# A change to a kernel

A Trainium2 kernel in Tile. Each change is traced through the code before it is run; then its result is given, and at the end why.

## The inputs

From the reference program:

~~~python
D_MODEL = 1024
BATCH = 1
SEQ = 256
DEPTH = 4
CHUNK = 64
Q_BLOCK = 128
N_MIXERS = 3
MLA_HEADS = 16
QK_NOPE = 64
QK_ROPE = 32
V_HEAD = 64
Q_LORA = 384
KV_LORA = 256
ROPE_THETA = 10000.0
CONV_WIDTH = 31
POOL_WINDOWS = (2, 4, 8, 16)
POOL_GROUPS = len(POOL_WINDOWS)
D_FF = 4 * D_MODEL
NORM_EPS = 1e-6
NEG_INF = -1e30
kernel_name = "hybrid_mla_conformer_pool_trunk"
_first_inputs = setup_inputs
_narrow_inputs = setup_inputs
~~~

The reference program's inputs, by name, type and shape:

~~~text
x: float32 [1, 256, 1024]
c: float32 [1, 1024]
positions: int32 [1, 256]
ada_w: float32 [4, 1024, 6144]
ada_b: float32 [4, 6144]
norm_g: float32 [4, 4, 1024]
mla_w_dq: float32 [2, 1024, 384]
mla_q_norm_g: float32 [2, 384]
mla_w_uq: float32 [2, 384, 1536]
mla_w_dkv: float32 [2, 1024, 288]
mla_kv_norm_g: float32 [2, 256]
mla_w_ukv: float32 [2, 256, 2048]
mla_w_o: float32 [2, 1024, 1024]
conv_w_pw1: float32 [1, 1024, 2048]
conv_b_pw1: float32 [1, 2048]
conv_w_dw: float32 [1, 31, 1024]
conv_b_dw: float32 [1, 1024]
conv_ln_g: float32 [1, 1024]
conv_ln_b: float32 [1, 1024]
conv_w_pw2: float32 [1, 1024, 1024]
conv_b_pw2: float32 [1, 1024]
pool_w: float32 [1, 4, 256, 256]
pool_b: float32 [1, 4, 256]
pool_scale: float32 [1, 1024]
ffn_w1: float32 [4, 1024, 4096]
ffn_w2: float32 [4, 4096, 1024]
~~~

## The kernel

This version passes the check below. Parts that the changes do not touch are left out, as marked.

~~~python
import math
from contextlib import ExitStack
import numpy as np
import concourse.bass as bass
import concourse.tile as tile
from concourse import mybir
from concourse.masks import make_identity
from concourse._compat import with_exitstack
F32 = mybir.dt.float32
F32R = mybir.dt.float32r
I32 = mybir.dt.int32
BF16 = mybir.dt.bfloat16
AF = mybir.ActivationFunctionType
ALU = mybir.AluOpType
AX = mybir.AxisListType
PSUM = bass.MemoryType.PSUM
P = 128
D = 1024
S = 256
NT = S // P
KT = D // P
DEPTH = 4
HEADS = 16
NOPE = 64
ROPE = 32
VH = 64
QL = 384
KVL = 256
QKD = NOPE + ROPE
CHUNK = 64
CW = 31
EPS = 1e-6
NEG = -1e30
HG = 4
NG = HEADS // HG
NFC = 16
SCALE = 1.0 / math.sqrt(QKD)
NRAW = 5
NADA = 4
NHL = 6
MV = (2, 4, 6)
LATE = 1
GFREE = 2
CF = 14
@with_exitstack
def tile_trunk(ctx: ExitStack, tc: tile.TileContext, x, cT, pos, invf, ada_w, ada_bg,
# ... lines 47 to 50 left out
    V = nc.vector
    A = nc.scalar
    G = nc.gpsimd
    T = nc.tensor
    cp = ctx.enter_context(tc.tile_pool(name="cp", bufs=1))
    raws = ctx.enter_context(tc.tile_pool(name="raws", bufs=NRAW))
    araws = ctx.enter_context(tc.tile_pool(name="araws", bufs=NADA))
    his = ctx.enter_context(tc.tile_pool(name="his", bufs=NHL))
    los = ctx.enter_context(tc.tile_pool(name="los", bufs=NHL))
    act = ctx.enter_context(tc.tile_pool(name="act", bufs=1))
    tmp = ctx.enter_context(tc.tile_pool(name="tmp", bufs=2))
    sm = ctx.enter_context(tc.tile_pool(name="sm", bufs=4))
    ps = ctx.enter_context(tc.tile_pool(name="ps", bufs=1, space=PSUM))
    dr = ctx.enter_context(tc.tile_pool(name="dr", bufs=3, space=bass.MemoryType.DRAM))
    def bank(tag, name):
        return ps.tile([P, 512], F32, tag=tag, name=name, bufs={"y": 4, "h": 3, "ada": 1}[tag])
    ctx.enter_context(tc.manual_schedule(engines={mybir.EngineType.SP}))
    ct_in = cp.tile([P, KT], F32, name="ct_in")
    nc.sync.dma_start(ct_in, cT)
    cp.tile([P, 16], F32, name="align_c")
    xs = cp.tile([P, NT, D], F32, name="xs")
    pos_sb = cp.tile([P, NT], I32, name="pos_sb")
    bg = cp.tile([P, 2, 512], F32, name="bg")
    G.memset(bg, 0.0)
    ident = cp.tile([P, P], F32, name="ident")
    make_identity(nc, ident)
    mhalf = cp.tile([P, 1], F32, name="mhalf")
    G.memset(mhalf, -0.5)
    ones_c = cp.tile([P, 32], F32, name="ones_c")
    G.memset(ones_c, 1.0)
    ones_f = cp.tile([P, P], F32, name="ones_f")
    G.memset(ones_f, 1.0)
    pick = cp.tile([40, 8], F32R, name="pick")
# ... lines 84 to 86 left out
    sh_cols = cp.tile([P, 40], F32, name="sh_cols")
    G.memset(sh_cols, 0.0)
    ones_r = cp.tile([1, P], F32R, name="ones_r")
    V.tensor_copy(ones_r, ones_f[0:1])
    c_act = cp.tile([P, KT, 32], F32, name="c_act")
    A.activation(c_act, ct_in.unsqueeze(2).to_broadcast([P, KT, 32]), AF.Silu)
    sm.tile([P, 40], F32, tag="align_s", name="align_s", bufs=1)
    HALF = (slice(0, 512), slice(512, 1024))
    def rsqrt_eps(*ms, eng=None):
        v = sm.tile([P, 1], F32, tag="v", name="v")
        if len(ms) == 1:
            G.tensor_scalar(v, ms[0], EPS, None, ALU.add)
        elif eng is V:
            line("dve", V.tensor_scalar(v, ms[0], ms[1], EPS, ALU.add, ALU.add))
        else:
            G.tensor_scalar(v, ms[0], ms[1], EPS, ALU.add, ALU.add)
        r = sm.tile([P, 1], F32, tag="r", name="r")
        gate["pow"] = G.tensor_tensor(r, v, mhalf, op=ALU.pow)
        return r
    last = {}
    def line(eng, ins):
        if eng in last:
            nosync(ins, last[eng])
        last[eng] = ins
        return ins
    def sq(src, n, acc):
        junk = tmp.tile([P, 512], BF16, tag="junk", name="junk", bufs=1)
        return A.activation(junk[:, :src.shape[-1]], src, AF.Square, scale=1.0 / math.sqrt(n),
                            accum_out=acc)
    gate = {"act": None, "dve": None, "pool": None, "pe": None, "free": 0}
    def nosync(ins, behind):
        tc.add_manual_dep(ins.ins, behind.ins.name,
                          mybir.DependencyInfo(mybir.DependencyClass.NoSync,
                                               mybir.DependencyReason.DATA),
                          reason="after the chain")
    def after(ins, eng):
        if gate[eng] is not None and -12 < gate["free"] <= 0:
            nosync(ins, gate[eng])
    fetched = {}
    def fetch(src):
        raw = raws.tile([P, D], F32, tag="raw", name="raw")[0:src.shape[0], 0:src.shape[1]]
        nc.sync.dma_start(raw, src)
        fetched[(src.tensor.name, src.offset)] = raw
    loaded = {}
    def load(src, pre=None, lined=False):
        key = (src.tensor.name, src.offset)
        if key in loaded:
            return loaded.pop(key)
        o = (slice(0, src.shape[0]), slice(0, src.shape[1]))
        if key not in fetched:
            fetch(src)
        raw = fetched.pop(key)
        if pre is not None:
            pre(raw)
        h = his.tile([P, D], F32R, tag="hi", name="hi")[o]
        l = los.tile([P, D], F32R, tag="lo", name="lo")[o]
        put = (lambda ins, eng: line(eng, ins)) if lined else after
        put(A.copy(h, raw), "act")
        put(V.tensor_tensor(l, raw, h.bitcast(F32), op=ALU.subtract), "dve")
        gate["free"] -= 1
        return h, l
# ... lines 148 to 150 left out
    units = []
    scope = [None]
    grp = {}
    def ada_fetch(n):
        for _ in range(n):
            if nfetched[0] == len(todo):
                return
            i, g, k = todo[nfetched[0]]
            nfetched[0] += 1
            raw = araws.tile([P, 2048], F32, tag="araw", name="araw")
            nc.sync.dma_start(raw, ada_w[i, g, k])
            units.append((i, g, k, raw))
            if k == 5:
                nc.sync.dma_start(bg[0:P:32], ada_bg[i, g])
    ALL = range(KT)
    def ada(n, vec=()):
        for _ in range(n):
            if not units:
                ada_fetch(1)
            if not units:
                return
            i, g, k, raw = units.pop(0)
            if k == 0:
                grp.clear()
            if k in vec:
                ck = c_act[:, k, 0:1]
                first = "acc" not in grp
                if first:
                    grp["acc"] = sum_tiles()
                for h, acc in enumerate(grp["acc"]):
                    sl = slice(D * h, D * h + D)
                    if first:
                        V.tensor_scalar(acc, raw[:, sl], ck, None, ALU.mult)
                    else:
                        V.scalar_tensor_tensor(acc, raw[:, sl], ck, acc,
                                               op0=ALU.mult, op1=ALU.add)
            else:
                ada_mm(c_act[:, k, :], [raw[:, D * h:D * h + D] for h in range(2)],
                       k == KT - 1 and "acc" not in grp)
            if k == KT - 1:
                ada_flush(True)
                row = act.tile([P, 512], F32, tag=f"row{g}", name=f"row{g}",
                               bufs=2 if g == 1 else 1)
                V.tensor_tensor(row, grp["pt"], bg[:, 0], op=ALU.add)
                if g == 1:
                    V.tensor_tensor(row, row, bg[:, 1], op=ALU.mult)
                else:
                    V.scalar_tensor_tensor(row[64:], row[64:], 1.0, bg[64:, 1],
                                           op0=ALU.add, op1=ALU.mult)
                rows[(i, g)] = row
    def sum_tiles():
        if scope[0] is None:
            return [tmp.tile([P, D], F32, tag="xa", name="acc") for _ in range(2)]
        t = scope[0].tile([P, 2 * D], F32, tag="acc", name="acc", bufs=1)
        return [t[:, 0:D], t[:, D:]]
    def ada_flush(stop=False):
        if "acc" in grp:
            ada_mm(ones_c, grp.pop("acc"), stop)
    def ada_mm(lhsT, raw, stop):
        first = "pt" not in grp
        if first:
            grp["pt"] = bank("ada", "adap")
        for j in range(4):
            mm = T.matmul(grp["pt"][32 * j:32 * j + 32, :], lhsT, raw[j // 2][:, HALF[j % 2]],
                          start=first, stop=stop)
            if gate["pe"] is not None:
                nosync(mm, gate["pe"])
        gate["ada"] = mm
    def first_unit(q, u, pt):
        raw = araws.tile([P, 2048], F32, tag="araw", name="araw")
        nc.sync.dma_start(raw, ada_w[0, 0, 2 * q + u])
        for k in range(4):
            T.matmul(pt[32 * k:32 * k + 32, :], c_act[:, 4 * u + k, :],
                     raw[:, 512 * k:512 * k + 512], start=(u == 0), stop=(u == 1))
    def first_cols(q, pt):
        row = tmp.tile([P, 512], F32, tag="v", name="row", bufs=3)
        V.tensor_copy(row, pt)
        b = bank("h", "cols")
        for n in range(4):
            gate["pe"] = T.matmul(b[:, n:n + 1], row[:, n * P:(n + 1) * P], sel,
                                  start=(n == 0), stop=(n == 3), skip_group_check=True)
        c4 = sm.tile([P, 4], F32, tag="c4", name="c4", bufs=2)
        V.tensor_tensor(c4, b[:, 0:4], bias4[:, q], op=ALU.add)
        V.tensor_tensor(c4[:, 2:4], c4[:, 2:4], gain4[:, q], op=ALU.mult)
        return c4
    bias4 = cp.tile([P, 4, 4], F32, name="bias4")
    gain4 = cp.tile([P, 4, 2], F32, name="gain4")
    sel = cp.tile([P, 1], F32, name="sel")
    def first_bias():
        V.tensor_reduce(sel, ident[:, 0:P:32], axis=AX.X, op=ALU.add)
        b = bank("h", "bgc")
        for a in range(2):
            for k in range(4):
                T.matmul(b[:, 16 * a + 4 * k:16 * a + 4 * k + 4], bg[:, a, k * P:(k + 1) * P],
                         ident[:, 0:P:32], start=(a == 0 and k == 0), stop=True,
                         skip_group_check=True)
        src = b[:, 0:32].rearrange("p (a g k t j) -> p a t j g k", a=2, g=2, k=2, t=2, j=2)
        dst = bias4.rearrange("p (j g) (t k) -> p t j g k", j=2, t=2)
        V.tensor_copy(dst[:, 0], src[:, 0, 0])
        V.tensor_scalar(dst[:, 1], src[:, 0, 1], 1.0, None, ALU.add)
        V.tensor_copy(gain4.rearrange("p (j g) k -> p j g k", j=2), src[:, 1, 1])
    bct = {}
    def spread(t, row, j):
        d = dr.tile([2, 512], F32, tag="row", name="rowd")
        ins = nc.gpsimd.dma_start(d, row[64 * j:64 * j + 64:32])
        if gate["pool"] is not None:
            nosync(ins, gate["pool"])
        nc.gpsimd.dma_start(t, d.rearrange("a n -> (a n)").unsqueeze(0).to_broadcast([P, D]))
    def bcast(tag, row, j):
        t = act.tile([P, D], F32, tag=f"bc_{tag}", name=f"bc_{tag}")
        spread(t, row, j)
        bct[tag] = t
    def prep(row):
        bcast("a", row, 1)
        bct["sh"] = row
    def shift_rows():
        row = bct["sh"]
        b = bank("h", "sh_ps")
        for k in range(4):
            T.matmul(b[:, 2 * k:2 * k + 2], row[:, k * P:(k + 1) * P], ident[:, 0:33:32],
                     start=(k == 0), stop=(k == 3), skip_group_check=True)
        for a in (0, 32):
            A.copy(sh_cols[:, a:a + 8].rearrange("p (j k) -> p j k", j=2),
                   b[:, 0:8].rearrange("p (k j) -> p j k", j=2))
        b2 = bank("h", "shT_ps")
        T.transpose(b2[0:40, 0:P], sh_cols, ident)
        st = act.tile([40, P], F32R, tag="shT", name="shT")
        shc = act.tile([P, 64], F32, tag="shc", name="shc", bufs=2)[:, 0:KT]
        A.copy(shc.rearrange("p (j k) -> p j k", j=2),
               b[:, 0:8].rearrange("p (k j) -> p j k", j=2))
        bct["shc"] = shc
        A.copy(st, b2[0:40, 0:P])
        V.tensor_tensor(st[32:40], b2[32:40, 0:P], st[32:40].bitcast(F32), op=ALU.subtract)
        bct["shT"] = st
    def cols(ms):
        return [ms[:, n:n + 1] for n in range(ms.shape[-1])]
    def squares(t):
        ms = sm.tile([P, 2], F32, tag="ms", name="ms")
        for n, sl in enumerate(HALF):
            line("act", sq(xs[:, t, sl], D, ms[:, n:n + 1]))
        return ms
    def scaled(t):
        xa = tmp.tile([P, D], F32, tag="xa", name="xa")
        for h in range(2):
            sl = slice(512 * h, 512 * h + 512)
            line("dve", V.tensor_tensor(xa[:, sl], xs[:, t, sl], bct["a"][:, sl], op=ALU.mult))
        return xa
    def shifts(h, tag):
        b = bank(tag, "hT_ps")
        T.matmul(b, bct["shT"], pick[:, 4 * h:4 * h + 4].unsqueeze(2).to_broadcast([40, 4, P]),
                 start=True, stop=False, skip_group_check=True)
        return b
    def transposed0(xa, r):
        dg = tmp.tile([P, P], F32, tag="dg", name="dg")
        line("act", A.activation(dg, ident, AF.Copy, scale=r))
        bs = []
        for h in range(2):
            b = shifts(h, "h")
            for k in range(4):
                kk = 4 * h + k
                T.matmul(b[:, k * P:(k + 1) * P], xa[:, kk * P:(kk + 1) * P], dg,
                         start=False, stop=True, skip_group_check=True)
            bs.append(b.rearrange("p (k t) -> p k t", k=4))
        return bs
    def transposed1(r, hi, lo):
        xa = tmp.tile([P, D], F32, tag="xa", name="xa")
        bks = []
        for ks in ((0, 1), (2, 3), (4, 5, 6, 7)):
            sl = slice(ks[0] * P, (ks[-1] + 1) * P)
            line("dve", V.scalar_tensor_tensor(xa[:, sl], xs[:, 1, sl], r, bct["a"][:, sl],
                                               op0=ALU.mult, op1=ALU.mult))
            for k in ks:
                if k in (0, 1, 2, 4):
                    b = bank("y", "hT_ps")
                    bks.append([])
                bk = b[:, (k % 4) * P:(k % 4 + 1) * P]
                gate["pe"] = T.transpose(bk, xa[:, k * P:(k + 1) * P], ident)
                bks[-1].append((bk, (slice(None), k, slice(P, S)), bct["shc"][:, k:k + 1]))
        for n, part in enumerate(bks):
            for bk, o, sh in part:
                gate["act"] = line("act", A.activation(hi[o], bk, AF.Identity, bias=sh))
            for bk, o, sh in part:
                gate["dve"] = line("dve", V.scalar_tensor_tensor(
                    lo[o], bk, sh, hi[o].bitcast(F32), op0=ALU.add, op1=ALU.subtract))
            if n == LATE:
                yield
    def planes():
        return [act.tile([P, KT, S], F32R, tag=f"hT_{p}", name=f"hT_{p}") for p in ("hi", "lo")]
    def start(hi, lo):
        def sums(t):
            ms = sm.tile([P, 2], F32, tag="ms", name="ms")
            for n in range(2):
                sq(xs[:, t, 512 * n:512 * n + 512], D, ms[:, n:n + 1])
            return rsqrt_eps(*cols(ms))
        def transposes(t):
            for kk in range(KT):
                line("pe", T.transpose(bs[kk // 2][:, (kk % 2) * S + t * P:(kk % 2) * S + t * P + P],
                                       xs[:, t, kk * P:(kk + 1) * P], ident))
        def root(t, r):
            dg = tmp.tile([P, P], F32, tag="dg", name="dg")
            A.activation(dg, ident, AF.Copy, scale=r)
            line("pe", T.matmul(rb[:, t * P:(t + 1) * P], ones_f, dg, start=(t == 0), stop=True,
                                skip_group_check=True))
        def down_weights(k):
            for src, w in ((w_dkv, KVL + ROPE), (w_dq, QL)):
                fetch(src[0].rearrange("p k n -> p (k n)")[:, w * k:w * (k + 2)])
        nc.sync.dma_start(xs[:, 0], x[0])
        nc.sync.dma_start(bg[0:P:32], ada_bg[0, 0])
        nc.sync.dma_start(xs[:, 1], x[1])
        bs = [bank("y", f"xT{q}") for q in range(4)]
        rs = []
        for t in range(NT):
            rs.append(sums(t))
            transposes(t)
        rb = bank("h", "rb")
        for t in range(NT):
            root(t, rs[t])
        rbs = tmp.tile([P, 512], F32, tag="v", name="rbs", bufs=3)
        A.copy(rbs[:, 0:S], rb[:, 0:S])
        first_bias()
        xnT = [tmp.tile([P, D], F32, tag="xa", name="xnT") for _ in range(2)]
        xnT = [xnT[q // 2][:, 512 * (q % 2):512 * (q % 2) + 512] for q in range(4)]
        for q in range(4):
            V.tensor_tensor(xnT[q].rearrange("p (k t) -> p k t", k=2),
                            bs[q].rearrange("p (k t) -> p k t", k=2),
                            rbs[:, 0:S].unsqueeze(1).to_broadcast([P, 2, S]), op=ALU.mult)
        gate["cols"] = []
        for q in range(4):
            pt = bank("ada" if q % 2 == 0 else "h", "adaf")
            first_unit(q, 0, pt)
            if q > 0:
# ... lines 382 to 385 left out
            c4 = first_cols(q, pt)
            gate["cols"].append(gate["pe"])
            v = tmp.tile([P, 512], F32, tag="v", name="hv", bufs=3)
            for k in range(2):
                kk = 2 * q + k
                sl = slice(S * k, S * k + S)
                line("act", A.activation(hi[:, kk], xnT[q][:, sl], AF.Identity,
                                         scale=c4[:, 2 + k:3 + k], bias=c4[:, k:k + 1]))
                line("dve", V.tensor_scalar(v[:, sl], xnT[q][:, sl], c4[:, 2 + k:3 + k],
                                            c4[:, k:k + 1], ALU.mult, ALU.add))
            for k in range(2):
                kk = 2 * q + k
                sl = slice(S * k, S * k + S)
                line("dve", V.tensor_tensor(lo[:, kk], v[:, sl], hi[:, kk].bitcast(F32),
                                            op=ALU.subtract))
        last.clear()
        ada_fetch(2)
        rope_tables()
        gate.update(act=None, dve=None)
    def small_loads():
        nc.sync.dma_start(qgs, q_g.rearrange("j p k -> p j k"))
        nc.sync.dma_start(kgs, kv_g.rearrange("j p k -> p j k"))
        for nm, src in (("b1", b_pw1), ("bd", b_dw), ("lg", ln_g), ("lb", ln_b)):
            nc.sync.dma_start(vecs[nm], src[0])
        nc.sync.dma_start(wd, w_dw[0])
    def y_squares(t, ys, n, ms):
        line("act", sq(ys[t][n], D, ms[:, n:n + 1]))
    def y_scaled(t, ys, h):
        v = tmp.tile([P, 512], F32, tag="v", name="v", bufs=3)
        line("dve", V.tensor_tensor(v, ys[t][h], bct["g"][:, HALF[h]], op=ALU.mult))
        return HALF[h], v
    def residual(t, vs, r):
        for sl, v in vs:
            line("dve", V.scalar_tensor_tensor(xs[:, t, sl], v, r, xs[:, t, sl],
                                               op0=ALU.mult, op1=ALU.add))
    def boundary(ys, units, planes=None, tokens=None):
        ada(units)
        last.clear()
        final = planes is None and tokens is None
        m0, m1 = [sm.tile([P, 2], F32, tag="msy", name="msy") for _ in range(NT)]
        y_squares(0, ys, 0, m0)
        y_squares(0, ys, 1, m0)
        v0 = [y_scaled(0, ys, h) for h in range(2)]
        residual(0, v0, rsqrt_eps(*cols(m0)))
        if final:
            nc.sync.dma_start(out[0], xs[:, 0])
        else:
            ms = squares(0)
            xa = scaled(0)
        y_squares(1, ys, 0, m1)
        if not final:
            r = rsqrt_eps(*cols(ms))
            if tokens is not None:
                tokens(xa, r)
            else:
                bs = transposed0(xa, r)
        v1 = [y_scaled(1, ys, 0)]
        y_squares(1, ys, 1, m1)
        r1 = rsqrt_eps(*cols(m1), eng=V)
        v1.append(y_scaled(1, ys, 1))
        if final:
            for v in v1:
                residual(1, [v], r1)
                nc.sync.dma_start(out[1, :, v[0]], xs[:, 1, v[0]])
            return
        residual(1, v1, r1)
        def fill0(h):
            o = (slice(None), slice(4 * h, 4 * h + 4), slice(0, P))
            line("act", A.copy(planes[0][o], bs[h]))
            line("dve", V.tensor_tensor(planes[1][o], bs[h], planes[0][o].bitcast(F32),
                                        op=ALU.subtract))
        if tokens is None:
            fill0(0)
        ms = squares(1)
        r = rsqrt_eps(*cols(ms), eng=V)
        if tokens is not None:
            tokens(scaled(1), r)
        else:
            rest = transposed1(r, *planes)
            next(rest)
            fill0(1)
            for _ in rest:
                pass
        gate["pool"] = gate["pow"]
        gate["free"] = GFREE
    def mm3(o, ah, al, bh, bl, start, stop, behind=None):
        mm = T.matmul(o, ah, bh, start=start, stop=False, skip_group_check=True)
        if behind is not None:
            nosync(mm, behind)
        T.matmul(o, ah, bl, start=False, stop=False, skip_group_check=True)
        return T.matmul(o, al, bh, start=False, stop=stop, skip_group_check=True)
    def colblock(src, hh, hl, name):
        parts = [load(src[p]) for p in range(2)]
        b = bank("h", name)
        for p, (wh, wl) in enumerate(parts):
            for k in range(4):
                kk = 4 * p + k
                for f in range(2):
                    s = slice(k * 256 + f * P, k * 256 + f * P + P)
                    mm3(b[:, 256 * f:256 * f + 256], wh[:, s], wl[:, s], hh[:, kk], hl[:, kk],
                        start=(kk == 0 and f == 0), stop=(kk == KT - 1))
        return b
    def rowblock(srcs, lh, ll, y, first, last, tiles_first=False):
        parts = [s_ if isinstance(s_, tuple) else load(s_) for s_ in srcs]
        ks = range(len(parts))
        if last:
            order = [(k, t, ns) for t in range(NT) for ns in HALF for k in ks]
        elif tiles_first:
            order = [(k, t, ns) for t in range(NT) for k in ks for ns in HALF]
        else:
            order = [(k, t, ns) for k in ks for t in range(NT) for ns in HALF]
        for k, t, ns in order:
            wh, wl = parts[k]
            ts = slice(t * P, (t + 1) * P)
            n = ns.start // 512
            mm = mm3(y[t][n][:, ns.start - 512 * n:ns.stop - 512 * n], lh[k][:, ts], ll[k][:, ts],
                     wh[:, ns], wl[:, ns], start=(first and k == 0), stop=(last and k == ks[-1]))
            if last:
                gate["pe"] = mm
    def y_banks():
        return [[bank("y", f"y{t}{n}") for n in range(2)] for t in range(NT)]
    def ffn(i, h, units, ahead, mid):
        hh, hl = h
        bcast("g", rows[(i, 1)], 1)
        y = None
        with tc.tile_pool(name=f"ffn{i}", bufs=3) as fp:
            scope[0] = fp
            pend = []
            for c in range(NFC):
                hb = colblock(w1[i, c], hh, hl, "h1")
                r = fp.tile([P, 512], F32, tag="r", name="r", bufs=2)
                A.activation(r, hb, AF.Relu)
                gh = fp.tile([P, 512], F32R, tag="gh", name="gh")
                A.activation(gh, r, AF.Square)
                V.tensor_tensor(r, r, r, op=ALU.mult)
                gl = fp.tile([P, 512], F32R, tag="gl", name="gl")
                gli = V.tensor_tensor(gl, r, gh.bitcast(F32), op=ALU.subtract)
                with tc.issue_after(gli.ins):
                    ada(units[c], vec=ALL)
                if c == CF:
                    ada_fetch(ahead)
                if c == NFC - 1:
                    ada_flush()
                    scope[0] = None
                if c == 12:
                    mid()
                pend.append((c, gh, gl))
                if len(pend) == 2 and c < NFC - 1:
                    if y is None:
                        y = y_banks()
                    cc, gh, gl = pend.pop(0)
                    rowblock([w2[i, 2 * cc + k] for k in range(2)], halves(gh), halves(gl), y,
                             cc == 0, False)
            rowblock([w2[i, 2 * cc + k] for cc in (NFC - 2, NFC - 1) for k in range(2)],
                     halves(pend[0][1]) + halves(pend[1][1]),
                     halves(pend[0][2]) + halves(pend[1][2]), y, False, True)
        return y
    def halves(g):
        return [g[:, 0:S], g[:, S:]]
    cs = cp.tile([P, NT, 2, 16], F32, name="cs")
    sn = cp.tile([P, NT, 2, 16], F32, name="sn")
    def rope_tables():
        nc.sync.dma_start(pos_sb, pos)
        fr = cp.tile([P, 16], F32, name="fr")
        nc.sync.dma_start(fr, invf.to_broadcast([P, 16]))
        pf = sm.tile([P, NT], F32, tag="pf", name="pf", bufs=1)
        V.tensor_copy(pf, pos_sb)
        ang = sm.tile([P, NT, 16], F32, tag="ang", name="ang", bufs=1)
# ... lines 554 to 556 left out
        kq = sm.tile([P, NT, 16], F32, tag="kq", name="kq", bufs=1)
        for mult in (2.0 ** 12, 1.0):
            full = 2.0 * math.pi * mult
            V.tensor_scalar(kq, ang, 1.0 / full, magic, ALU.mult, ALU.add)
            V.tensor_scalar(kq, kq, magic, None, ALU.subtract)
            rest = full
            for s in range(5):
                if s < 4:
                    q = 2.0 ** (math.floor(math.log2(rest)) - 6)
                    part = math.floor(rest / q) * q
                else:
                    part = rest
                rest -= part
                V.scalar_tensor_tensor(ang, kq, -part, ang, op0=ALU.mult, op1=ALU.add)
        lim = 3.1415925
        V.tensor_scalar(ang, ang, lim, -lim, ALU.min, ALU.max)
        A.activation(sn[:, :, 0], ang, AF.Sin)
        V.tensor_scalar(sn[:, :, 1], sn[:, :, 0], -1.0, None, ALU.mult)
        V.scalar_tensor_tensor(ang, ang, -1.0, ang, op0=ALU.mult, op1=ALU.max)
        V.tensor_scalar(ang, ang, -1.0, math.pi / 2, ALU.mult, ALU.add)
        A.activation(cs[:, :, 0], ang, AF.Sin)
        V.tensor_copy(cs[:, :, 1], cs[:, :, 0])
    def rope(t, src, dst, nh):
        def bc(tab):
            return tab[:, t].unsqueeze(1).to_broadcast([P, nh, 2, 16])
        X = src.rearrange("p h (a f) -> p h a f", a=2)
        w = nh * ROPE
        pool = sm if nh == 1 else tmp
        ab = pool.tile([P, 2 * w], F32, tag="ra" if nh == 1 else "xa", name="ra", bufs=2)
        a, b = [ab[:, w * n:w * n + w].rearrange("p (h a f) -> p h a f", h=nh, a=2)
                for n in range(2)]
        V.tensor_tensor(a, X, bc(cs), op=ALU.mult)
        V.tensor_tensor(b, X, bc(sn), op=ALU.mult)
        V.tensor_tensor(dst[:, :, 0:16], a[:, :, 0], b[:, :, 1], op=ALU.add)
        V.tensor_tensor(dst[:, :, 16:32], a[:, :, 1], b[:, :, 0], op=ALU.add)
    def mla(i, h, units, ahead):
        j = i // 3
        hh, hl = h
        vec = MV if i == 0 else ()
        with tc.tile_pool(name=f"mla{i}", bufs=1) as mp:
            qg, kg = qgs[:, j], kgs[:, j]
            kT = mp.tile([P, HG, S], F32, name="kT")
            qT = mp.tile([P, HG, S], F32, name="qT")
            ends = mp.tile([P, 2, NT, 128], F32, name="ends")[:, :, :, 0:QKD + 2]
# ... lines 601 to 604 left out
            qr = mp.tile([P, NT, HEADS, ROPE], F32, name="qr")
# ... lines 606 to 618 left out
            def stats(bs, rank):
                ms = sm.tile([P, 2], F32, tag="ms", name="ms")
                for t in range(NT):
                    line("act", sq(bs[t][:, :rank], rank, ms[:, t:t + 1]))
                v = sm.tile([P, 2], F32, tag="v2", name="v2", bufs=2)
                G.tensor_scalar(v, ms, EPS, None, ALU.add)
                r = sm.tile([P, 2], F32, tag="r2", name="r2", bufs=2)
                G.tensor_tensor(r, v, mhalf.to_broadcast([P, 2]), op=ALU.pow)
                return r
            def normed(bs, rank, r, nm, behind=None):
                pbs = [bank("h", f"{nm}T") for _ in range((rank + 255) // 256)]
                for t in range(NT):
                    cn = tmp.tile([P, D], F32, tag="xa", name="cn")
# ... lines 632 to 640 left out
            def gained(pts, gains, nm):
                hi = mp.tile([P, len(pts), S], F32R, name=f"{nm}_hi")
                lo = mp.tile([P, len(pts), S], F32R, name=f"{nm}_lo")
                for k, b in enumerate(pts):
                    line("act", A.activation(hi[:, k], b, AF.Copy, scale=gains[:, k:k + 1]))
                for k, b in enumerate(pts):
                    line("dve", V.scalar_tensor_tensor(lo[:, k], b, gains[:, k:k + 1],
                                                       hi[:, k].bitcast(F32),
                                                       op0=ALU.mult, op1=ALU.subtract))
                return hi, lo
# ... lines 651 to 671 left out
            def up_weights(g):
                fetch(w_ukv[j, g])
                fetch(w_uq[j, g])
            oh = act.tile([P, KT, S], F32R, tag="hT_hi", name="o_hi")
            ol = act.tile([P, KT, S], F32R, tag="hT_lo", name="o_lo")
            def last_rows():
                n = QKD + 2
                b = bank("h", "ends_ps")
                for w in range(2):
                    for t in range(NT):
                        c0 = w * S + t * P
                        T.transpose(b[0:n, c0:c0 + P], ends[:, w, t], ident)
                A.copy(qT[NOPE:n], b[NOPE:n, 0:S].unsqueeze(1).to_broadcast([n - NOPE, HG, S]))
                V.tensor_copy(kT[NOPE:n],
                              b[NOPE:n, S:].unsqueeze(1).to_broadcast([n - NOPE, HG, S]))
            def heads(dst, b):
                b = b.rearrange("p (f t) -> p f t", f=2)
                A.copy(dst[0:NOPE, 0:HG:2], b[0:NOPE])
                V.tensor_copy(dst[0:NOPE, 1:HG:2], b[NOPE:])
            def keys(g):
                v_ = mp.tile([P, NT, HG, VH], F32, tag="v", name="v_sb", bufs=2)
# ... lines 693 to 709 left out
            def query_rope():
                ws = [w_qr0, w_qr1]
                for t in range(NT):
                    b = bank("h", "qr_ps")
                    ts = slice(t * P, (t + 1) * P)
                    for k in range(3):
                        wh, wl = ws[k // 2]
                        c = slice(512 * (k % 2), 512 * (k % 2) + 512)
                        mm3(b, cqh[:, k, ts], cql[:, k, ts], wh[:, c], wl[:, c],
                            start=(k == 0), stop=(k == 2))
                    rope(t, b.rearrange("p (h d) -> p h d", h=HEADS), qr[:, t], HEADS)
# ... lines 721 to 738 left out
            def project(g):
                if g == 1:
                    ada(units[1], vec)
                v_ = keys(g)
                if g == 0:
                    last_rows()
                    query_rope()
                queries(g)
                return kT, qT, v_
            def scores(g, kT, qT, v_, tag="y"):
                n = QKD + 2
                p0 = mp.tile([P, HG, P], F32, tag="p0", name="p0")
                p1 = mp.tile([P, HG, S], F32, tag="p1", name="p1")
                mx = sm.tile([P, NT, HG], F32, tag="mx", name="mx")
                nm = sm.tile([P, NT, HG], F32, tag="nm", name="nm")
                su = sm.tile([P, NT, HG], F32, tag="su", name="su")
                rc = sm.tile([P, NT, HG], F32, tag="rc", name="rc")
# ... lines 756 to 774 left out
            def values(g, p0, p1, v_, tag="y"):
                ptA = mp.tile([P, HG, S], F32, tag="ptA", name="ptA")
                ptB = mp.tile([P, HG, P], F32, tag="p0", name="ptB")
# ... lines 778 to 798 left out
            def out_rows(g):
                rowblock([w_o[j, 2 * g + k] for k in range(2)],
                         [oh[:, 2 * g + k] for k in range(2)],
                         [ol[:, 2 * g + k] for k in range(2)], y, g == 0, False)
# ... lines 803 to 822 left out
    def conv(i, h, units, ahead):
        j = i // 3
        hh, hl = h
        with tc.tile_pool(name=f"conv{i}", bufs=1) as vp:
            scope[0] = vp
            i32 = vp.tile([P, 32], F32, name="i32")
# ... lines 829 to 832 left out
            up = [vp.tile([P, 288], F32, name=f"up{k}") for k in range(3)]
# ... lines 834 to 837 left out
            def taps(m, u4, dg, c0, w):
                b = bank("h", "dw_ps")
                for mm in range(8):
                    for q in range(4):
                        T.matmul(b[32 * q:32 * q + 32, 0:w], dg[:, mm, q, :],
                                 u4[:, q, mm + c0:mm + c0 + w], start=(mm == 0), stop=(mm == 7))
                uc = vp.tile([P, S], F32, tag="uc", name="uc", bufs=2)
                A.activation(uc[:, 0:w], b[:, 0:w], AF.Identity, bias=vecs["bd"][:, m:m + 1])
                for t in range(w // P):
                    T.transpose(ctok[c0 // P + t][m // 4][:, (m % 4) * P:(m % 4) * P + P],
                                uc[:, t * P:(t + 1) * P], ident)
            def diags(m):
                dg = vp.tile([P, 8, 4, 32], F32, tag="dg", name="dg", bufs=2)
                V.tensor_tensor(dg, wd[:, m].rearrange("p (a b) -> p a b", a=8).unsqueeze(3)
                                .to_broadcast([P, 8, 4, 32]),
                                i32.unsqueeze(1).unsqueeze(1).to_broadcast([P, 8, 4, 32]),
                                op=ALU.mult)
                return dg
            def spread_taps(m, ud):
                u4 = vp.tile([P, 4, 264], F32, tag="u4", name="u4", bufs=3)
                for jj in range(4):
                    nc.sync.dma_start(u4[32 * jj:32 * jj + 32],
                                      ud[:, :, 8 * jj:8 * jj + 264].rearrange("b r t -> r b t"))
                return m, u4
# ... lines 862 to 865 left out
            for m in range(KT):
# ... lines 867 to 870 left out
                sg = vp.tile([P, S], F32, tag="sg", name="sg", bufs=2)
# ... lines 872 to 875 left out
                ud = dr.tile([4, 32, 288], F32, tag="ud", name="ud")
# ... lines 877 to 889 left out
            nosync(A.activation(vp.tile([P, 1], F32, name="warm"), vecs["lb"][:, 0:1], AF.Silu),
# ... lines 891 to 897 left out
            sh_ = act.tile([P, KT, S], F32R, tag="hT_hi", name="s_hi")
            sl_ = act.tile([P, KT, S], F32R, tag="hT_lo", name="s_lo")
            un = []
            for t in range(NT):
                st = sm.tile([P, 2, 6], F32, tag="st", name="st")
                for n in range(2):
                    V.bn_stats(st[:, n], ctok[t][n])
                mv = sm.tile([P, 2], F32, tag="mv", name="mv")
                V.bn_aggr(mv, st)
                r = rsqrt_eps(mv[:, 1:2])
                xn = tmp.tile([P, D], F32, tag="xa", name="un")
# ... lines 909 to 916 left out
            for t in range(NT):
# ... lines 918 to 922 left out
                for g in range(2):
# ... lines 924 to 927 left out
                    sv = vp.tile([P, 4, 264], F32, tag="u4", name="sv", bufs=3)
# ... lines 929 to 943 left out
    def pool_consts(pp, j):
        psc = pp.tile([P, D], F32, name="psc")
        nc.sync.dma_start(psc, pool_s[j].to_broadcast([P, D]))
        band = pp.tile([P, 4, NT, P + 16], F32, name="band")
        nc.sync.dma_start(band, pool_band)
        shb = pp.tile([P, D], F32, name="shb")
        spread(shb, bct["sh"], 0)
        return psc, band, shb
    def pool(i, head, consts, units, ahead):
        j = i // 3
        psc, band, shb = consts
        def gains(raw):
            r = raw.rearrange("p (g k d) -> p g k d", g=2, k=2)
            for g in range(2):
                sl = 512 * gains.n + 256 * g
                V.tensor_tensor(r[:, g], r[:, g],
                                psc[:, sl:sl + 256].unsqueeze(1).to_broadcast([P, 2, 256]),
                                op=ALU.mult)
            gains.n += 1
        gains.n = 0
        def gain_row(raw):
            V.tensor_tensor(raw, raw, psc[0:1, :], op=ALU.mult)
# ... lines 966 to 968 left out
        hs = []
        def tokens(xa, r):
            for h in range(2):
                sl = slice(512 * h, 512 * h + 512)
                line("dve", V.scalar_tensor_tensor(xa[:, sl], xa[:, sl], r, shb[:, sl],
                                                   op0=ALU.mult, op1=ALU.add))
            hs.append(xa)
        head(tokens=tokens)
        for k in range(2):
            fetch(w1[i, 0, k])
        ada(units)
        wp = [load(pool_w[j, k], gains) for k in range(2)]
        bh, bl = load(pool_b[j], gain_row)
        prep(rows[(i, 2)])
        shift_rows()
        bcast("g", rows[(i, 1)], 0)
        ph = act.tile([P, KT, S], F32R, tag="hT_hi", name="p_hi")
        pl = act.tile([P, KT, S], F32R, tag="hT_lo", name="p_lo")
        for t in range(NT):
            for h in range(2):
                b = bank("h", "pT_ps")
                for k in range(4):
                    kk = 4 * h + k
                    ks = slice(kk * P, (kk + 1) * P)
                    T.matmul(b[:, k * P:(k + 1) * P], hs[t][:, ks], band[:, kk // 2, t, 0:P],
                             start=(k == 0), stop=(t == 0), skip_group_check=True)
                    if t:
                        T.matmul(b[:, k * P:k * P + 16], hs[0][:, ks],
                                 band[:, kk // 2, 0, P:P + 16], start=False, stop=True,
                                 skip_group_check=True)
                o = (slice(None), slice(4 * h, 4 * h + 4), slice(t * P, (t + 1) * P))
                b = b.rearrange("p (k t) -> p k t", k=4)
                gate["act"] = A.copy(ph[o], b)
                gate["dve"] = V.tensor_tensor(pl[o], b, ph[o].bitcast(F32), op=ALU.subtract)
        gate["free"] = 0
        y = y_banks()
        for t in range(NT):
            ts = slice(t * P, (t + 1) * P)
            for n in range(2):
                ns = slice(512 * n, 512 * n + 512)
                T.matmul(y[t][n], ones_r, bh[:, ns], start=True, stop=False, skip_group_check=True)
                T.matmul(y[t][n], ones_r, bl[:, ns], start=False, stop=False, skip_group_check=True)
            for g in range(4):
                for k in range(2):
                    a, b = wp[g // 2]
                    ws = slice((2 * (g % 2) + k) * 256, (2 * (g % 2) + k) * 256 + 256)
                    kk = 2 * g + k
                    mm3(y[t][g // 2][:, 256 * (g % 2):256 * (g % 2) + 256], ph[:, kk, ts],
                        pl[:, kk, ts], a[:, ws], b[:, ws], start=False, stop=(k == 1))
        return y
    MIX = {
        0: ([2, 4, 2, 3, 3, 2], 0, 1),
        1: ([0, 0, 2, 0, 1, 2, 1, 0, 1], 3, 4),
        2: (1, 3, 3),
        3: ([0, 2, 0, 0, 0, 0], 0, 0),
    }
    FF = {
        0: ([1, 2, 1, 0, 2, 0, 3, 0, 2, 2, 0, 0, 0, 1, 0, 0], 1, 3),
        1: ([1, 1, 0, 1, 2, 2, 1, 2, 2, 2, 1, 0, 0, 1, 0, 0], 4, 3),
        2: ([0, 2, 0, 2, 0, 3, 1, 1, 2, 0, 2, 0, 1, 3, 0, 1], 3, 0),
        3: ([0, 0, 0, 0, 0, 0, 0, 0, 0, 0, 0, 0, 0, 0, 0, 0], 0, 0),
    }
    qgs = cp.tile([P, q_g.shape[0], 3], F32, name="qgs")
    kgs = cp.tile([P, kv_g.shape[0], 2], F32, name="kgs")
    vecs = {nm: cp.tile([P, w], F32, name=f"cv_{nm}")
            for nm, w in (("b1", 16), ("bd", 8), ("lg", 8), ("lb", 8))}
    wd = cp.tile([P, KT, 32], F32, name="wd")
    y = consts = None
    for s in range(nsub + 1):
        i, m = s // 2, s % 2
        sched = (FF if m else MIX).get(i)
        def head(**kw):
            boundary(y, sched[1], **kw)
        if s == nsub:
            boundary(y, 0)
        elif m == 0 and i % 3 == 2:
            y = pool(i, head, consts, sched[0], sched[2])
            pp.close()
        else:
            hi, lo = planes()
            if s == 0:
                start(hi, lo)
                small_loads()
            else:
                head(planes=(hi, lo))
            if m:
                if i % 3 == 1:
                    pp = ExitStack()
                    pool_p = pp.enter_context(tc.tile_pool(name=f"pool{i + 1}", bufs=1))
                def mid():
                    if i + 1 < DEPTH:
                        prep(rows[(i + 1, 0)])
                        if (i + 1) % 3 != 2:
                            shift_rows()
                    if i % 3 == 1:
                        nonlocal consts
                        consts = pool_consts(pool_p, (i + 1) // 3)
                y = ffn(i, (hi, lo), sched[0], sched[2], mid)
            else:
                y = (mla if i % 3 == 0 else conv)(i, (hi, lo), sched[0], sched[2])
def layout(inp):
    def f(a):
        return np.ascontiguousarray(np.asarray(a))
    n = {k: np.asarray(v) for k, v in inp.items()}
# ... lines 1073 to 1079 left out
    o["ada_w"] = f(n["ada_w"].reshape(DEPTH, KT, P, 6, D)[:, :, :, order]
                   .reshape(DEPTH, KT, P, 3, 2 * D).transpose(0, 3, 1, 2, 4))
    first = n["ada_w"][0].reshape(2, 4, P, 6, 4, 256)[:, :, :, [0, 1]]
    o["ada_w"][0, 0] = first.transpose(4, 0, 2, 1, 3, 5).reshape(KT, P, 2 * D)
    b = n["ada_b"].reshape(DEPTH, 6, D)[:, order].reshape(DEPTH, 3, 4, 512)
    g = n["norm_g"].reshape(DEPTH, 4, 2, 512)
# ... lines 1086 to 1130 left out
    o["pool_band"][:, :, 1, :P] = band[:, P:, P:].transpose(1, 0, 2)
    o["w1"] = f(n["ffn_w1"].reshape(DEPTH, 2, 4, P, NFC, 256).transpose(0, 4, 1, 3, 2, 5)
                .reshape(DEPTH, NFC, 2, P, D))
    o["w2"] = f(n["ffn_w2"].reshape(DEPTH, 4 * KT, P, D))
    return o
_OUT = (NT, P, D)
def kernel(**inputs):
# ... lines 1138 to 1143 left out
    for name, a in layout(inputs).items():
        arrays[f"in_{name}_dram"] = a
        args.append(nc.dram_tensor(f"in_{name}_dram", a.shape, _mybir.dt.from_np(a.dtype),
                                   kind="ExternalInput").ap())
    args.append(nc.dram_tensor("out_0_dram", _OUT, _mybir.dt.from_np(np.dtype("float32")),
# ... lines 1149 to 1154 left out
~~~

## The check

Each version is built for the chip and then run in the instruction-level simulator with its race detector on. The run must end, and the outputs must be finite and agree with the reference within bounds. A version can fail by a data race, a semaphore race, a deadlock, NaN or inf, wrong values, a read of memory that it has not written, or a refusal by the build. The simulator fills memory that was never written with NaN and refuses most reads of bytes that still belong to an earlier tile. Tile gives a tile its slot at its first write; tiles of one tag take their slots in the order in which the code first writes them, while other ready work may be reordered; a deadlock over slots is found when the kernel is built. The race detector takes semaphore waits and drains, with what follows from them, as order. Queue order serves between TensorE's matmuls and transposes, except in the row-tile case below; on another engine it does not order a compute instruction's write after an earlier compute instruction's read, whatever the distance. It also counts as data races, when nothing orders them, two engines on one PSUM bank and 32-partition quadrant, reads included; two matmuls from different row tiles of one tiling mode into one bank and quadrant; and two Pool instructions in which different Q7 cores both read or both write the same 16 partitions, the cores being counted from each operand's start partition. A wait on an engine's compute instruction covers its earlier compute instructions. Most reads of SBUF or PSUM bytes last written under another tensor's name are refused, padding included.

## Change 1, to the kernel above

~~~diff
--- before.py
+++ after.py
@@ -289,6 +289,10 @@
         for n, sl in enumerate(HALF):
             line("act", sq(xs[:, t, sl], D, ms[:, n:n + 1]))
         return ms
+    xx = {}
+    def keep_squares(t, ms):
+        xx[t] = sm.tile([P, 1], F32, tag="xx", name="xx", bufs=2)
+        G.tensor_scalar(xx[t], ms[:, 0:1], ms[:, 1:2], EPS, ALU.add, ALU.add)
     def scaled(t):
         xa = tmp.tile([P, D], F32, tag="xa", name="xa")
         for h in range(2):
@@ -312,10 +316,12 @@
                          start=False, stop=True, skip_group_check=True)
             bs.append(b.rearrange("p (k t) -> p k t", k=4))
         return bs
-    def transposed1(r, hi, lo):
+    def transposed1(r, hi, lo, rest):
         xa = tmp.tile([P, D], F32, tag="xa", name="xa")
         bks = []
         for ks in ((0, 1), (2, 3), (4, 5, 6, 7)):
+            if ks[0] == 4:
+                rest()
             sl = slice(ks[0] * P, (ks[-1] + 1) * P)
             line("dve", V.scalar_tensor_tensor(xa[:, sl], xs[:, 1, sl], r, bct["a"][:, sl],
                                                op0=ALU.mult, op1=ALU.mult))
@@ -341,6 +347,8 @@
             ms = sm.tile([P, 2], F32, tag="ms", name="ms")
             for n in range(2):
                 sq(xs[:, t, 512 * n:512 * n + 512], D, ms[:, n:n + 1])
+            if t == 1:
+                keep_squares(t, ms)
             return rsqrt_eps(*cols(ms))
         def transposes(t):
             for kk in range(KT):
@@ -418,56 +426,89 @@
         for sl, v in vs:
             line("dve", V.scalar_tensor_tensor(xs[:, t, sl], v, r, xs[:, t, sl],
                                                op0=ALU.mult, op1=ALU.add))
-    def boundary(ys, units, planes=None, tokens=None):
+    def cross(t, v, n, prev):
+        sl, v = v
+        junk = tmp.tile([P, 512], BF16, tag="junk2", name="junk2", bufs=1)
+        acc = sm.tile([P, 1], F32, tag="xv", name="xv", bufs=4)
+        line("dve", V.tensor_tensor_reduce(out=junk, in0=v, in1=xs[:, t, sl], scale=2.0 / D,
+                                           scalar=prev, op0=ALU.mult, op1=ALU.add, accum_out=acc))
+        return acc
+    def root_ahead(t, r, xv, vv):
+        v2 = sm.tile([P, 1], F32, tag="v2s", name="v2s", bufs=2)
+        line("dve", V.tensor_tensor(v2, vv[:, 0:1], vv[:, 1:2], op=ALU.add))
+        a = sm.tile([P, 1], F32, tag="ra1", name="ra1", bufs=2)
+        line("dve", V.tensor_scalar(a, v2, r, xv, ALU.mult, ALU.add))
+        b = sm.tile([P, 1], F32, tag="rb1", name="rb1", bufs=2)
+        line("dve", V.tensor_scalar(b, a, r, xx[t], ALU.mult, ALU.add))
+        r2 = sm.tile([P, 1], F32, tag="r", name="r")
+        gate["pow"] = G.tensor_tensor(r2, b, mhalf, op=ALU.pow)
+        return r2
+    def boundary(ys, units, planes=None, tokens=None, first=None):
         ada(units)
         last.clear()
         final = planes is None and tokens is None
         m0, m1 = [sm.tile([P, 2], F32, tag="msy", name="msy") for _ in range(NT)]
+        vv = sm.tile([P, 2], F32, tag="vv", name="vv", bufs=2)
         y_squares(0, ys, 0, m0)
         y_squares(0, ys, 1, m0)
         v0 = [y_scaled(0, ys, h) for h in range(2)]
-        residual(0, v0, rsqrt_eps(*cols(m0)))
+        residual(0, v0, rsqrt_eps(*cols(m0), eng=V))
         if final:
             nc.sync.dma_start(out[0], xs[:, 0])
-        else:
-            ms = squares(0)
-            xa = scaled(0)
-        y_squares(1, ys, 0, m1)
-        if not final:
-            r = rsqrt_eps(*cols(ms))
-            if tokens is not None:
-                tokens(xa, r)
-            else:
-                bs = transposed0(xa, r)
-        v1 = [y_scaled(1, ys, 0)]
-        y_squares(1, ys, 1, m1)
-        r1 = rsqrt_eps(*cols(m1), eng=V)
-        v1.append(y_scaled(1, ys, 1))
-        if final:
+            y_squares(1, ys, 0, m1)
+            v1 = [y_scaled(1, ys, 0)]
+            y_squares(1, ys, 1, m1)
+            r1 = rsqrt_eps(*cols(m1), eng=V)
+            v1.append(y_scaled(1, ys, 1))
             for v in v1:
                 residual(1, [v], r1)
                 nc.sync.dma_start(out[1, :, v[0]], xs[:, 1, v[0]])
             return
-        residual(1, v1, r1)
+        ms = squares(0)
+        r = rsqrt_eps(*cols(ms))
+        y_squares(1, ys, 0, m1)
+        v1 = [y_scaled(1, ys, 0)]
+        line("act", sq(v1[0][1], D, vv[:, 0:1]))
+        xa = tmp.tile([P, D], F32, tag="xa", name="xa")
+        for h in range(2):
+            line("dve", V.tensor_tensor(xa[:, HALF[h]], xs[:, 0, HALF[h]], bct["a"][:, HALF[h]],
+                                        op=ALU.mult))
+            if h == 0:
+                xv = cross(1, v1[0], 0, 0.0)
+        if tokens is not None:
+            tokens(xa, r)
+        else:
+            bs = transposed0(xa, r)
+        y_squares(1, ys, 1, m1)
+        v1.append(y_scaled(1, ys, 1))
+        r1 = rsqrt_eps(*cols(m1), eng=V)
+        line("act", sq(v1[1][1], D, vv[:, 1:2]))
+        xv = cross(1, v1[1], 1, xv)
         def fill0(h):
             o = (slice(None), slice(4 * h, 4 * h + 4), slice(0, P))
             line("act", A.copy(planes[0][o], bs[h]))
-            line("dve", V.tensor_tensor(planes[1][o], bs[h], planes[0][o].bitcast(F32),
-                                        op=ALU.subtract))
+            return lambda: line("dve", V.tensor_tensor(
+                planes[1][o], bs[h], planes[0][o].bitcast(F32), op=ALU.subtract))
         if tokens is None:
-            fill0(0)
-        ms = squares(1)
-        r = rsqrt_eps(*cols(ms), eng=V)
+            low = [fill0(h) for h in range(2)]
+        r = root_ahead(1, r1, xv, vv)
+        if tokens is None:
+            low[0]()
+        residual(1, v1[:1], r1)
         if tokens is not None:
+            residual(1, v1[1:], r1)
             tokens(scaled(1), r)
         else:
-            rest = transposed1(r, *planes)
+            if first is not None:
+                first(0)
+            rest = transposed1(r, *planes, lambda: residual(1, v1[1:], r1))
             next(rest)
-            fill0(1)
+            low[1]()
             for _ in rest:
                 pass
+        keep_squares(1, squares(1))
         gate["pool"] = gate["pow"]
-        gate["free"] = GFREE
+        gate["free"] = GFREE if first is None else 0
     def mm3(o, ah, al, bh, bl, start, stop, behind=None):
         mm = T.matmul(o, ah, bh, start=start, stop=False, skip_group_check=True)
         if behind is not None:
@@ -504,22 +545,54 @@
                 gate["pe"] = mm
     def y_banks():
         return [[bank("y", f"y{t}{n}") for n in range(2)] for t in range(NT)]
-    def ffn(i, h, units, ahead, mid):
+    def mlp_head(i, h):
         hh, hl = h
+        parts = [load(w1[i, 0, p]) for p in range(2)]
+        banks = []
+        def tile_of(t):
+            ts = slice(t * P, (t + 1) * P)
+            b = bank("h", "h0")[:, 0:256]
+            banks.append(b)
+            n = 0
+            for low in (False, True):
+                for kk in range(KT):
+                    wh, wl = parts[kk // 4]
+                    c = slice(256 * (kk % 4), 256 * (kk % 4) + 256)
+                    for st, mv in ((hl, wh),) if low else ((hh, wh), (hh, wl)):
+                        T.matmul(b, st[:, kk, ts], mv[:, c], start=(n == 0), stop=(n == 3 * KT - 1),
+                                 skip_group_check=True)
+                        n += 1
+        return tile_of, banks
+    def ffn(i, h, units, ahead, mid, first):
+        hh, hl = h
+        tile_of, banks = first
         bcast("g", rows[(i, 1)], 1)
         y = None
         with tc.tile_pool(name=f"ffn{i}", bufs=3) as fp:
             scope[0] = fp
             pend = []
             for c in range(NFC):
-                hb = colblock(w1[i, c], hh, hl, "h1")
                 r = fp.tile([P, 512], F32, tag="r", name="r", bufs=2)
-                A.activation(r, hb, AF.Relu)
                 gh = fp.tile([P, 512], F32R, tag="gh", name="gh")
-                A.activation(gh, r, AF.Square)
-                V.tensor_tensor(r, r, r, op=ALU.mult)
                 gl = fp.tile([P, 512], F32R, tag="gl", name="gl")
-                gli = V.tensor_tensor(gl, r, gh.bitcast(F32), op=ALU.subtract)
+                if c == 0:
+                    tile_of(1)
+                    g2 = bank("h", "gT")
+                    for t in range(NT):
+                        rt = r[:, 256 * t:256 * t + 256]
+                        A.activation(rt, banks[t], AF.Relu)
+                        V.tensor_tensor(rt, rt, rt, op=ALU.mult)
+                        for f in range(2):
+                            T.transpose(g2[:, 256 * f + P * t:256 * f + P * t + P],
+                                        rt[:, P * f:P * f + P], ident)
+                    A.copy(gh, g2)
+                    gli = V.tensor_tensor(gl, g2, gh.bitcast(F32), op=ALU.subtract)
+                else:
+                    hb = colblock(w1[i, c], hh, hl, "h1")
+                    A.activation(r, hb, AF.Relu)
+                    A.activation(gh, r, AF.Square)
+                    V.tensor_tensor(r, r, r, op=ALU.mult)
+                    gli = V.tensor_tensor(gl, r, gh.bitcast(F32), op=ALU.subtract)
                 with tc.issue_after(gli.ins):
                     ada(units[c], vec=ALL)
                 if c == CF:
@@ -1023,9 +1096,9 @@
         3: ([0, 2, 0, 0, 0, 0], 0, 0),
     }
     FF = {
-        0: ([1, 2, 1, 0, 2, 0, 3, 0, 2, 2, 0, 0, 0, 1, 0, 0], 1, 3),
-        1: ([1, 1, 0, 1, 2, 2, 1, 2, 2, 2, 1, 0, 0, 1, 0, 0], 4, 3),
-        2: ([0, 2, 0, 2, 0, 3, 1, 1, 2, 0, 2, 0, 1, 3, 0, 1], 3, 0),
+        0: ([0, 2, 2, 1, 2, 1, 2, 1, 2, 1, 0, 0, 0, 1, 0, 0], 0, 3),
+        1: ([0, 1, 2, 2, 2, 2, 1, 2, 2, 2, 2, 0, 0, 2, 0, 0], 0, 3),
+        2: ([0, 2, 2, 2, 1, 2, 1, 2, 2, 1, 2, 0, 1, 2, 0, 1], 0, 0),
         3: ([0, 0, 0, 0, 0, 0, 0, 0, 0, 0, 0, 0, 0, 0, 0, 0], 0, 0),
     }
     qgs = cp.tile([P, q_g.shape[0], 3], F32, name="qgs")
@@ -1046,11 +1119,12 @@
             pp.close()
         else:
             hi, lo = planes()
+            first = mlp_head(i, (hi, lo)) if m else None
             if s == 0:
                 start(hi, lo)
                 small_loads()
             else:
-                head(planes=(hi, lo))
+                head(planes=(hi, lo), first=first and first[0])
             if m:
                 if i % 3 == 1:
                     pp = ExitStack()
@@ -1063,7 +1137,7 @@
                     if i % 3 == 1:
                         nonlocal consts
                         consts = pool_consts(pool_p, (i + 1) // 3)
-                y = ffn(i, (hi, lo), sched[0], sched[2], mid)
+                y = ffn(i, (hi, lo), sched[0], sched[2], mid, first)
             else:
                 y = (mla if i % 3 == 0 else conv)(i, (hi, lo), sched[0], sched[2])
 def layout(inp):
~~~

### Trace

1. Hunks in order.
 - `keep_squares`: Pool writes `xx[t]`, sm tag `xx`, 2 bufs.
 - `transposed1`: takes a callback `rest`, run before k 4..7.
 - `start`: keeps the squares of t=1.
 - `cross`, `root_ahead`: new tags `junk2`, `xv`, `v2s`, `ra1`, `rb1`; `boundary` adds `vv`.
 - `boundary`: reordered. `fill0` now issues only the Act copy and returns a lambda for the `lo` plane write. A `first(0)` call is added.
 - `mlp_head`: loads `w1[i,0]` and defines `tile_of`, one `h` bank per token tile.
 - `ffn`: c=0 goes through `tile_of(1)`, a Relu, a square and transposes into `g2`.
 - `FF` counts change; the caller makes `first` before `head`.

2. Does the algebra in `root_ahead` hold? `a = v2*r + xv`, then `b = a*r + xx`. With v2 = sum(v²)/D, xv = 2·sum(v·xs)/D and xx = sum(xs²)/D + EPS, b is the mean square of xs + r·v, plus EPS. `cross` chains its second half through `scalar=prev`, and both calls precede either `residual(1, ...)`. The formula is right.

3. Who writes `xx[1]` before its first read? At s=0 `start` does, through `if t == 1: keep_squares(t, ms)`. Later, `keep_squares(1, squares(1))` runs at the end of each non-final boundary, after both halves of xs[:,1] are updated: the second half inside `rest()` at ks=(4,5,6,7), or directly in the tokens branch. The value is current when the next boundary reads it.

4. Operands. `cross` reads two fp32 SBUF tensors starting at partition 0, so both inputs start in one quadrant. Its `junk2` output is BF16 while `acc` is F32. The two pointer scalars of `tensor_scalar(a, v2, r, xv)` are both F32, which satisfies the shared-dtype condition the Trainium skill gives in "DVE: scalar operands, raw-bit mode, write accounting and state across instructions". `root_ahead`'s power runs on Pool over SBUF only. The printed lines do not show the builder's checks on `tensor_tensor_reduce`; nothing visible is illegal.

5. Unit counts. FF0 was 14 in the body plus 1 in the head = 15; it is now 0+2+2+1+2+1+2+1+2+1+1 = 15. FF1 was 16+4 = 20 and is now 20. FF2 was 18+3 = 21 and is now 21. Reckoning from MIX0's 16 units, FF0 reaches 30 by c=12 and (1,0) ends at 24, so `rows[(1, 0)]` exists at `mid()`. FF1 goes from 41 to 59 by c=12, and (2,0) ends at 48. Fetch-ahead of 4 in MIX1 fits the 4 `araw` slots, and those units are consumed from c=1. The lines that define `todo` are left out, but the totals match the passing code.

6. PSUM slots. In a planes boundary, `transposed0` takes two of the 3 `h` banks and `first(0)` the third. `tile_of(1)` takes the bank of bs[0], free once `fill0(0)`'s copy and `low[0]()` have read it. `g2` takes the bank of bs[1], free after `low[1]()`. `banks[0]`, `banks[1]` and `g2` are three together, and all are released before c=2 needs more. `transposed1` takes four `y` banks (k = 0, 1, 2, 4); every read of `ys` is written earlier. No cycle over slots.

7. Other slots. `v` has 3 bufs: v0[0], v0[1], v1[0], then v1[1] in v0[0]'s slot, whose last reader `residual(0, v0, ...)` precedes it. `his` and `los` have 6 each, and `mlp_head` holds 2 of each until `tile_of(1)`. No later load comes between. `r` has 4 bufs for r0, r, r1, r2. These fit.

8. Which bytes does `first(0)` read? The call is `tile_of(0)` with ts = 0:128, and its loop is `for low in (False, True): for kk in range(KT)`. With low=False it reads `hh[:, kk, 0:128]` for kk = 0..7. With low=True the stationary operand is `hl[:, kk, 0:128]`, first kk=0, middle kk=4, last kk=7. `hh, hl = h` is the same pair (hi, lo) passed as `planes`.

9. Who has written them by then? `low = [fill0(h) for h in range(2)]` issues both `A.copy(planes[0][o], bs[h])`, so hi is complete for tokens 0..127. The lo writes are deferred: `low[0]()` fills `planes[1][:, 0:4, 0:128]` before `first(0)`. `low[1]()`, which fills `planes[1][:, 4:8, 0:128]`, stands after `next(rest)`, and `rest = transposed1(...)` stands after `first(0)`.

10. Could another line close it? `transposed1` writes `(slice(None), k, slice(P, S))`, tokens 128..255 only, and follows as well. `residual(1, v1[:1], r1)` touches xs. The lambda runs only when called, so the V instruction does not exist when the matmul is traced. Tile takes dependencies from the order of the code: the matmuls for kk=4..7 get no read-after-write edge on `low[1]()`, which becomes instead a write after a read.

11. What is in the bytes? `lo` comes from `planes()`, a new `hT_lo` tile with bufs 1 for each sub-layer. At s=1 the earlier user of that slot is mla's `o_lo` (`ol`), also tag `hT_lo`. The new tile takes the slot at its first write, `low[0]()`; kk 4..7 at tokens 0..127 still hold `o_lo` data. The first such read is the low pass at kk=4 in the s=1 boundary. It is refused as another tile's bytes, before a finite wrong value could be compared.

12. c=0 of `ffn`, briefly: `rt` is [P tokens, 256]; each transpose writes 128 columns at 256f+128t, giving the [f][token] layout that `halves(gh)` expects. Squaring before the transpose agrees with Relu². This place is sound.

13. Weighing: algebra, counts and banks close. The read of `lo[:, 4:8, 0:128]` ahead of `low[1]()` is fixed by code order and occurs on every schedule, first at s=1. A builder objection to `tensor_tensor_reduce` is only possible. The forecast is a refused read of bytes this tile has not written.

Verdict before the run: it reads memory that it has not written, or goes out of bounds (chance of passing: 4 in 100).

### Result

The version read memory that it had not written, or went out of bounds.

~~~text
RuntimeError: Attempt to read data for sbuf tensor hT_lo_1483 (id: 242) accessed memory that's potentially conflicting with
  - o_lo_614 (line 749, id: 133)
~~~

## Trying a fix

Steps 8 to 11 found this fault: `hT_lo_1483` in the message is the `lo` plane, and `o_lo_614` is the `ol` of `mla` that held its slot. The `low[1]()` write has to be issued before `first(0)`; moving it there keeps the early matmuls beside `transposed1`.

~~~diff
--- before.py
+++ after.py
@@ -500,9 +500,9 @@
             tokens(scaled(1), r)
         else:
+            low[1]()
             if first is not None:
                 first(0)
             rest = transposed1(r, *planes, lambda: residual(1, v1[1:], r1))
             next(rest)
-            low[1]()
             for _ in rest:
                 pass
~~~

With both `low` calls traced before `first(0)`, all eight k slices of `lo` for tokens 0 to 127 are written and the matmuls wait for them. `tile_of(1)` already follows the whole boundary. No tile or bank is added, and `bs[1]` is released sooner. The remaining risk is a fault that the refused read hid, in the values of `tensor_tensor_reduce` or the later boundaries; the counts and slots recounted there hold, so a pass is likely. Chance of passing: 85 in 100.

The patched version passed the check.

The patched version passed, which confirms that issuing `low[1]()` before `first(0)` suffices under the check; it was not run on a chip. This cures the fault and keeps the early matmuls. It gives up some freedom on the Vector line: `transposed1` now queues behind `low[1]()` even in boundaries where `first` is None, which need no such order. A guard on `first` could spare those; that variant was not run.

## Why change 1 failed

The deciding rule comes from the stated check: most reads of bytes last written under another tensor's name are refused, the matmul's read of `lo` here among them. With it goes the rule of step 10, that Tile takes dependencies from the order of the code, so a write traced after its reader gives that reader nothing to wait for.

Before the change, `fill0(h)` issued the Act copy and the Vector write together, and the first matmuls on the planes stood in `colblock`, called from `ffn` after the whole boundary. Both `fill0` calls were therefore traced before any reader. The write of `lo[:, 4:8, 0:128]` stood after `next(rest)` before the change too; what moved ahead of it is the reader, `first(0)`.

A chip would be harmed too: at s=1, by code order, it multiplies stale `o_lo` residuals in place of this sub-layer's. How large the error becomes was not measured.

The trace in hindsight. The forecast was right, and by the true cause. Step 9 decided it, step 10 excluded `transposed1` as a writer, and step 11 named the old owner, which the message confirms. Step 6 names c=2 where `colblock` at c=1 is already the first to ask for another `h` bank; the Relu reads of `banks[0]` and `banks[1]` are issued in c=0, so no cycle follows. Recounted: the FF sums of 15, 20 and 21 units, the four `y` banks and the write range 4:8 by 0:128 agree with the code. The doubt in steps 4 and 13 about `tensor_tensor_reduce` is settled for the build and simulator, since the patched version keeps `cross`. Step 5 leaned on the left-out definition of `todo`. Step 11's "for each sub-layer" is too wide, since the pool sub-layer calls no `planes()` and takes the tag as `p_lo`; the fault does not turn on it. Step 11's s=1 and kk=4 are likely; the message gives neither.

To carry over. When a change moves a reader earlier in the code, or a write later, as into a lambda, list each write beside the bytes it covers, and compare those ranges with what every consumer traced before that write reads, over its full loop.
